# A change to a kernel

A Trainium2 kernel in Tile. Each change is traced through the code before it is run; then its result is given, and at the end why.

## The inputs

From the reference program:

~~~python
D_MODEL = 1024
BATCH = 1
SEQ = 512
DEPTH = 2
N_MIXERS = 3
POOL_WINDOWS = (2, 4, 8, 16)
POOL_GROUPS = len(POOL_WINDOWS)
POOL_GROUP_DIM = D_MODEL // POOL_GROUPS
SGU_CHUNK = 128
SGU_WIDTH = D_MODEL
SGU_HEAD_DIM = 128
SGU_HEADS = SGU_WIDTH // SGU_HEAD_DIM
MLA_HEADS = 16
MLA_Q_LORA = 256
MLA_KV_LORA = 128
MLA_NOPE = 128
MLA_ROPE = 64
MLA_V = 128
ROPE_THETA = 10000.0
Q_BLOCK = 128
D_FF = 4 * D_MODEL
RMS_EPS = 1e-6
LN_EPS = 1e-5
MAX_POS_OFFSET = 4096
N_POOL_LAYERS = len(range(0, DEPTH, N_MIXERS))
N_SGU_LAYERS = len(range(1, DEPTH, N_MIXERS))
N_MLA_LAYERS = len(range(2, DEPTH, N_MIXERS))
kernel_name = 'hybrid_pool_sgu_mla_decoder'
~~~

The reference program's inputs, by name, type and shape:

~~~text
x: float32 [1, 512, 1024]
c: float32 [1, 1024]
positions: int32 [1, 512]
ada_w: float32 [2, 1024, 6144]
ada_b: float32 [2, 6144]
norm_mix_g: float32 [2, 1024]
norm_mlp_g: float32 [2, 1024]
pool_w: float32 [1, 4, 256, 256]
pool_scale: float32 [1, 1024]
sgu_w_in: float32 [1, 1024, 2048]
sgu_ln_g: float32 [1, 1024]
sgu_ln_b: float32 [1, 1024]
sgu_w_s: float32 [1, 8, 128, 128]
sgu_b_s: float32 [1, 8, 128]
sgu_w_out: float32 [1, 1024, 1024]
mla_w_dq_dkv: float32 [0, 1024, 448]
mla_q_norm_g: float32 [0, 256]
mla_kv_norm_g: float32 [0, 128]
mla_w_uq: float32 [0, 256, 3072]
mla_w_ukv: float32 [0, 128, 4096]
mla_w_o: float32 [0, 2048, 1024]
mlp_w1: float32 [2, 1024, 4096]
mlp_w2: float32 [2, 4096, 1024]
final_g: float32 [1024]
~~~

## The kernel

This version passes the check below.

~~~python
from contextlib import ExitStack
import concourse.bass as bass
import concourse.tile as tile
from concourse import mybir
from concourse._compat import with_exitstack
F32 = mybir.dt.float32
F32R = mybir.dt.float32r
AF = mybir.ActivationFunctionType
ALU = mybir.AluOpType
PSUM = bass.MemoryType.PSUM
PE = mybir.EngineType.PE
P = 128
D = 1024
S = 512
KD = D // P
NT = S // P
HEADS = 8
RMS_EPS = 1e-6
LN_EPS = 1e-5
SWEEP = 7
V_C, V_ADAB, V_MIX, V_MLP, V_N = 0, 8, 104, 120, 136
def c_sc(n, k):
    return 24 * n + 2 * k
def c_sh(n, k):
    return 24 * n + 2 * k + 1
def c_g(n, k):
    return 24 * n + 16 + k
@with_exitstack
def decoder_kernel(ctx: ExitStack, tc: tile.TileContext, xtok, vecs, rows, fgrow, ada0, adag, ada1, pool_w, w1s, w1, w2, w_v, w_u, w_o, wsT, lnp, bs, out):
    nc = tc.nc
    V, A, G, T = nc.vector, nc.scalar, nc.gpsimd, nc.tensor
    ctx.enter_context(tc.manual_schedule(engines={PE}))
    cp = ctx.enter_context(tc.tile_pool(name="cp", bufs=1))
    w4 = ctx.enter_context(tc.tile_pool(name="w4", bufs=3))
    wts = ctx.enter_context(tc.tile_pool(name="wts", bufs=5))
    sm = ctx.enter_context(tc.tile_pool(name="sm", bufs=3))
    ps = ctx.enter_context(tc.tile_pool(name="ps", bufs=4, space=PSUM))
    xz = ctx.enter_context(tc.tile_pool(name="xz", bufs=4, space=PSUM))
    ALL = slice(None)
    def f32(t):
        return t.bitcast(F32)
    def bank(name, pool=None):
        pool = pool or ps
        return pool.tile([P, S], F32, name=name, tag="mm" if pool is ps else "xz")
    vec = cp.tile([P, V_N], F32, name="vec")
    nc.sync.dma_start(vec, vecs)
    ones = cp.tile([P, P], F32, name="ones")
    V.memset(ones, 1.0)
    ident = cp.tile([P, P], F32, name="ident")
    G.memset(ident, 0.0)
    G.affine_select(out=ident, in_=ident, compare_op=ALU.not_equal, fill=1.0, base=0, pattern=[[-1, P]], channel_multiplier=1)
    mhalf = cp.tile([P, 4], F32, name="mhalf")
    G.memset(mhalf, -0.5)
    cb = cp.tile([P, D], F32, name="cb")
    mods = [cp.tile([P, 48], F32, name=f"mods{i}") for i in range(2)]
    scl = [[cp.tile([P, KD], F32, name=f"scl{i}{n}") for n in range(2)] for i in range(2)]
    x = cp.tile([P, NT, D], F32, name="x")
    hh = cp.tile([P, KD, S], F32R, name="hh")
    hl = cp.tile([P, KD, S], F32R, name="hl")
    gb = cp.tile([P, D], F32, name="gb")
    def mod(i, c):
        return mods[i][:, c : c + 1]
    def raw4(src):
        r = w4.tile([P, D], F32, name="raw", tag="w4")
        nc.sync.dma_start(r, src)
        return r
    def split(r):
        h = wts.tile([P, D], F32R, name="wh", tag="wh")
        l = wts.tile([P, D], F32R, name="wl", tag="wl")
        A.activation(h, r, AF.Copy)
        V.tensor_tensor(l, r, f32(h), ALU.subtract)
        return h, l
    def cut(hl_, *ix):
        return hl_[0][ix], hl_[1][ix]
    def mm3(o, w, m, first, last, **kw):
        (wh, wl), (mh, ml) = w, m
        T.matmul(o, wl, mh, start=first, stop=False, **kw)
        T.matmul(o, wh, ml, start=False, stop=False, **kw)
        T.matmul(o, wh, mh, start=False, stop=last, **kw)
    def finish_mods(i, b, pm):
        V.tensor_tensor(mods[i][:, 2 * b : 2 * b + 2], pm, vec[:, V_ADAB + 48 * i + 2 * b : V_ADAB + 48 * i + 2 * b + 2], ALU.add)
        n, q = divmod(b, 12)
        if q < 8:
            g0 = (V_MIX, V_MLP)[n] + 8 * i + q
            V.scalar_tensor_tensor(scl[i][n][:, q : q + 1], mod(i, 2 * b), 1.0, vec[:, g0 : g0 + 1], ALU.add, ALU.mult)
    pmv = {}
    def ada_tile(i, t, src, get):
        r = get()
        nc.sync.dma_start(r, src)
        b, j = divmod(t, 2)
        if j == 0:
            pmv[i, b] = sm.tile([P, 2], F32, name="pmv", tag="pmv")
        V.scalar_tensor_tensor(r, r, 1.0, cb, ALU.mult, ALU.mult, accum_out=pmv[i, b][:, j : j + 1])
        if j == 1:
            finish_mods(i, b, pmv.pop((i, b)))
    def get4():
        return w4.tile([P, D], F32, name="ada", tag="w4")
    def spread_cols(cols):
        dg = w4.tile([P, KD, P], F32, name="dg", tag="w4")
        for k in range(KD):
            G.tensor_scalar(dg[:, k], ident, cols[:, k : k + 1], None, ALU.mult)
        for n in range(2):
            po = bank("pb")
            T.matmul(po, ones, dg[:, 4 * n : 4 * n + 4], start=True, stop=True)
            A.activation(gb[:, S * n : S * n + S], po, AF.Copy)
    def rsqrt(src, mul, eps, n):
        v = sm.tile([P, n], F32, name="rv", tag=f"rv{n}")
        V.tensor_scalar(v, src, mul, eps, ALU.mult, ALU.add)
        r = sm.tile([P, n], F32, name="rr", tag=f"rr{n}")
        G.tensor_tensor(r, v, mhalf[:, 0:n], ALU.pow)
        t = sm.tile([P, n], F32, name="rt", tag=f"rt{n}")
        V.scalar_tensor_tensor(t, v, -0.5, r, ALU.mult, ALU.mult)
        V.tensor_tensor(t, t, r, ALU.mult)
        V.scalar_tensor_tensor(r, t, 1.5, r, ALU.add, ALU.mult)
        return r
    with tc.tile_pool(name="st", bufs=1) as st, tc.tile_pool(name="st2", bufs=2) as st2:
        row = st.tile([P, 3 * D], F32, name="row")
        nc.sync.dma_start(row[0:1], rows)
        for t in range(NT):
            nc.sync.dma_start(x[:, t], xtok[t])
        W = P + 16
        edge = st.tile([P, 16], F32, name="edge")
        for t in range(16):
            G.memset(edge[:, t : t + 1], 1.0 / (t + 1))
        band = []
        for g in range(4):
            win = 2 << g
            pm = st.tile([P, 2, W], F32, name=f"band{g}")
            G.memset(pm, 1.0 / win)
            G.tensor_copy(pm[:, 0, : win - 1], edge[:, : win - 1])
            for n in range(2):
                m = pm[:, n]
                G.affine_select(out=m, in_=m, compare_op=ALU.is_ge, fill=0.0, base=0, pattern=[[1, W]], channel_multiplier=-1)
                G.affine_select(out=m, in_=m, compare_op=ALU.is_ge, fill=0.0, base=win - 1, pattern=[[-1, W]], channel_multiplier=1)
                G.tensor_tensor(m[:, 0:P], m[:, 0:P], ident, ALU.subtract)
            band.append(pm)
        ca = st.tile([P, KD], F32, name="ca")
        A.activation(ca, vec[:, V_C : V_C + KD], AF.Silu)
        for n in range(2):
            pc = bank("pc")
            T.matmul(pc, ones[0:1, :], row[0:1, S * n : S * n + S], start=True, stop=True)
            A.activation(cb[:, S * n : S * n + S], pc, AF.Silu)
        cab = st.tile([P, KD, P], F32, name="cab")
        for k in range(KD):
            A.activation(cab[:, k], ones, AF.Copy, scale=ca[:, k : k + 1])
        psb = st.tile([P, D], F32, name="psb")
        for n in range(2):
            pc = bank("pc")
            T.matmul(pc, ones[0:1, :], row[0:1, 2 * D + S * n : 2 * D + S * n + S], start=True, stop=True)
            A.activation(psb[:, S * n : S * n + S], pc, AF.Copy)
        slots = [(w4, "w4")] * 3 + [(wts, "wh"), (wts, "wl")] * 5
        nslot = [0]
        def get_any():
            pool, tag = slots[nslot[0] % len(slots)]
            nslot[0] += 1
            return pool.tile([P, D], F32, name="ada", tag=tag)
        def ada(n, k):
            for j in range(2):
                ada_tile(0, 24 * n + 2 * k + j, ada0[16 * n + 2 * k + j], get_any)
        ss = cp.tile([P, NT], F32, name="ss")
        sq = st.tile([P, D], F32, name="sq")
        for t in range(NT):
            A.activation(sq, x[:, t], AF.Square, accum_out=ss[:, t : t + 1])
        rt = rsqrt(ss, 1.0 / D, RMS_EPS, NT)
        xn = [st.tile([P, D], F32, name=f"xn{t}") for t in range(NT)]
        for t in range(NT):
            A.activation(xn[t], x[:, t], AF.Copy, scale=rt[:, t : t + 1])
        pw = st.tile([P, KD, 256], F32, name="pw")
        b0 = st.tile([P, KD], F32, name="b0")
        xf = st.tile([P, KD, S], F32, name="xf")
        ssg = st.tile([P, NT, 4], F32, name="ssg")
        def window(k):
            po = bank("pq")
            c = slice(P * k, P * k + P)
            for t in range(NT):
                n = P if t == NT - 1 else W
                T.matmul(po[:, P * t : P * t + n], xn[t][:, c], band[k // 2][:, 1 if t else 0, 0:n], start=(t == 0), stop=(t == NT - 1), skip_group_check=True)
            return po
        def gains(g):
            po = bank("pg")
            for j in range(2):
                r = get_any().rearrange("p (k c) -> p k c", k=KD)
                nc.sync.dma_start(r, adag[2 * g + j])
                o = po[:, P * j : P * j + P]
                for k in range(KD):
                    T.matmul(o, cab[:, k], r[:, k], start=(k == 0), stop=False)
                c0 = D + 256 * g + P * j
                T.matmul(o, ones[0:1, :], row[0:1, c0 : c0 + P], start=False, stop=True)
            gp = st2.tile([P, 256], F32, name="gp", tag="gp")
            V.tensor_tensor(gp, po[:, 0:256], psb[:, 256 * g : 256 * g + 256], ALU.mult)
            c = slice(2 * g, 2 * g + 2)
            V.tensor_tensor(pw[:, c], pw[:, c], gp.unsqueeze(1).to_broadcast([P, 2, 256]), ALU.mult)
        def group(g):
            win = 2 << g
            ks = 2 * g, 2 * g + 1
            bg, sh = b0[:, 2 * g : 2 * g + 2], mods[0][:, 4 * g + 1 : 4 * g + 4 : 2]
            V.tensor_scalar(bg, sh, float(win), 1.0 / win, ALU.mult, ALU.mult)
            V.tensor_tensor(bg, bg, sh, ALU.subtract)
            pd = []
            for k in ks:
                p = st2.tile([P, S], F32, name="pd", tag=f"pd{k % 2}")
                A.activation(p, win_of.pop(k), AF.Identity, bias=b0[:, k : k + 1], scale=scl[0][0][:, k : k + 1])
                pd.append(p)
            po = [bank("po", xz) for _ in range(NT)]
            for j in range(2):
                for t in range(NT):
                    T.matmul(po[t][:, 0:256], pd[j][:, P * t : P * t + P], pw[:, 2 * g + j], start=(j == 0), stop=(j == 1))
            c = slice(256 * g, 256 * g + 256)
            for t in range(NT):
                V.tensor_tensor(x[:, t, c], x[:, t, c], po[t][:, 0:256], ALU.add)
                A.activation(sq[:, 0:256], x[:, t, c], AF.Square, accum_out=ssg[:, t, g : g + 1])
        def feature_major(g):
            for k in (2 * g, 2 * g + 1):
                px = bank("px")
                for t in range(NT):
                    T.transpose(px[:, P * t : P * t + P], x[:, t, P * k : P * k + P], ident)
                A.activation(xf[:, k], px, AF.Copy)
        win_of = {}
        for g in range(4):
            ada(0, 2 * g)
            ada(0, 2 * g + 1)
            if g == 0:
                nc.sync.dma_start(pw, pool_w)
            for k in (2 * g, 2 * g + 1):
                win_of[k] = window(k)
            gains(g)
            if g:
                feature_major(g - 1)
            group(g)
        feature_major(3)
        s4 = cp.tile([P, NT], F32, name="s4")
        V.tensor_reduce(s4, ssg, mybir.AxisListType.X, ALU.add)
        r4 = rsqrt(s4, 1.0 / D, RMS_EPS, NT)
        diag = st.tile([P, NT, P], F32, name="diag")
        V.tensor_tensor(diag, ident.unsqueeze(1).to_broadcast([P, NT, P]), r4.unsqueeze(2).to_broadcast([P, NT, P]), ALU.mult)
        rb = bank("rb", xz)
        T.matmul(rb, ones, diag, start=True, stop=True)
        def norm_fm(k):
            t = st2.tile([P, S], F32, name="ht", tag="ht")
            V.scalar_tensor_tensor(t, xf[:, k], scl[0][1][:, k : k + 1], rb, ALU.mult, ALU.mult)
            A.activation(hh[:, k], t, AF.Identity, bias=mod(0, c_sh(1, k)))
            V.scalar_tensor_tensor(hl[:, k], t, mod(0, c_sh(1, k)), f32(hh[:, k]), ALU.add, ALU.subtract)
        def sweep_w(k):
            r = w4.tile([P, D], F32, name="raw", tag="w4")
            nc.sync.dma_start(r[:, 0 : P * SWEEP], w1s[k])
            h = wts.tile([P, D], F32R, name="wh", tag="wh")
            l = wts.tile([P, D], F32R, name="wl", tag="wl")
            c = slice(0, P * SWEEP)
            A.activation(h[:, c], r[:, c], AF.Copy)
            V.tensor_tensor(l[:, c], r[:, c], f32(h)[:, c], ALU.subtract)
            return h, l
        sweep = [bank("po") for _ in range(4)] + [bank("po", xz) for _ in range(SWEEP - 4)]
        for k in range(KD):
            ada(1, k)
            wk = sweep_w(k)
            norm_fm(k)
            for f in range(SWEEP):
                mm3(sweep[f], cut(wk, ALL, slice(P * f, P * f + P)), (hh[:, k], hl[:, k]), k == 0, k == KD - 1)
    def mlp(i, first, extra, last):
        with (
            tc.tile_pool(name="gq", bufs=3) as gq,
            tc.tile_pool(name="su", bufs=1) as su,
            tc.tile_pool(name="op", bufs=2) as op,
            tc.tile_pool(name="w2p", bufs=3) as w2p,
            tc.tile_pool(name="yp", bufs=1) as yp,
        ):
            y = yp.tile([P, NT, D], F32, name="y")
            g = {}
            def put(f, po):
                c, q = divmod(f, 8)
                j, p = divmod(q, 4)
                if p == 0:
                    g[c, j] = gq.tile([P, 4, S], F32, name="g", tag="g")
                t = g[c, j][:, p]
                A.activation(t, po, AF.Relu)
                A.activation(t, t, AF.Square)
            def quad(c, r, j):
                return g[c, j].rearrange("p a (h r t) -> p a h r t", h=2, r=2)[:, :, :, r]
            def f_prep(u):
                c, f = u
                return split(raw4(w1[i, 8 * c + f]))
            def f_run(u, w):
                c, f = u
                po = bank("po")
                wv = w[0].rearrange("p (k c) -> p k c", k=KD), w[1].rearrange("p (k c) -> p k c", k=KD)
                for k in range(KD):
                    mm3(po, cut(wv, ALL, k), (hh[:, k], hl[:, k]), k == 0, k == KD - 1)
                put(8 * c + f, po)
            held = {}
            def b_of(c, r, n):
                t = w2p.tile([P, 4, S], F32, name="b", tag="b")
                nc.sync.dma_start(t, w2[i, c, r, n])
                return t
            def p_prep(u):
                c, m = u
                H = held
                def s_tile(name):
                    return su.tile([P, 4, 2, P], F32, name=name, tag=name)
                if m == 1:
                    wb = H["b11"] = b_of(c, 0, 0)
                    a = quad(c, 0, 0)
                elif m == 5:
                    H["b12"] = b_of(c, 0, 1)
                    wb = H["t"] = H.pop("b11")
                    V.tensor_tensor(wb, H["b12"], wb, ALU.subtract)
                    a = H["s"] = s_tile("s")
                    V.tensor_tensor(a, quad(c, 1, 0), quad(c, 1, 1), ALU.add)
                elif m == 6:
                    H["b22"] = b_of(c, 1, 1)
                    wb = H["t"]
                    V.tensor_tensor(wb, H["b22"], wb, ALU.subtract)
                    a = H["s"]
                    V.tensor_tensor(a, a, quad(c, 0, 0), ALU.subtract)
                    H["u"] = s_tile("u")
                    V.tensor_tensor(H["u"], quad(c, 0, 0), quad(c, 1, 0), ALU.subtract)
                elif m == 3:
                    wb = H["b22"]
                    a = H["s"]
                    V.tensor_tensor(a, quad(c, 0, 1), a, ALU.subtract)
                elif m == 7:
                    wb = H.pop("b12")
                    V.tensor_tensor(wb, H.pop("b22"), wb, ALU.subtract)
                    a = H.pop("u")
                    H.pop("s")
                elif m == 2:
                    wb = H["b21"] = b_of(c, 1, 0)
                    a = quad(c, 0, 1)
                else:
                    wb = H.pop("t")
                    V.tensor_tensor(wb, H.pop("b21"), wb, ALU.subtract)
                    a = quad(c, 1, 1)
                oh = op.tile([P, 4, 2, P], F32R, name="oh", tag="oh")
                ol = op.tile([P, 4, 2, P], F32R, name="ol", tag="ol")
                A.activation(oh, a, AF.Copy)
                V.tensor_tensor(ol, a, f32(oh), ALU.subtract)
                w = [split(wb[:, 2 * q : 2 * q + 2].rearrange("p a b -> p (a b)")) for q in range(2)]
                return (oh, ol), w
            X, Z = {}, {}
            TAKES = {1: (0, 0), 5: (1, 1), 6: (0, 1), 3: (0, 1), 7: (1, 1), 2: (0, 0), 4: (1, 0)}
            LAST = {2: (0, 0), 3: (0, 1), 7: (1, 1), 4: (1, 0)}
            seen = set()
            def p_run(u, ready, halves=(0, 1)):
                c, m = u
                o, w = ready
                banks = X if m in (1, 6, 7, 4) else Z
                first, fin = m in (1, 5, 2), m in (4, 3, 2)
                if first:
                    for hf in halves:
                        banks[hf] = bank("pm", xz)
                for p in range(4):
                    wv = cut(w[p // 2], ALL, slice(S * (p % 2), S * (p % 2) + S))
                    for hf in halves:
                        mm3(banks[hf], cut(o, ALL, p, hf), wv, first and p == 0, fin and p == 3, skip_group_check=True)
                for hf in halves:
                    r, dh = TAKES[m]
                    t = 2 * hf + r
                    yt = y[:, t, S * dh : S * dh + S]
                    if (t, dh) in seen:
                        V.tensor_tensor(yt, yt, banks[hf], ALU.add)
                    else:
                        seen.add((t, dh))
                        A.activation(yt, banks[hf], AF.Copy)
                    if c == 3 and LAST.get(m) == (r, dh):
                        last(t, dh, yt)
            done = first(put)
            units = [("f", (0, f)) for f in range(done, 8)]
            for c in range(4):
                fs = [("f", (c + 1, f)) for f in range(8)] if c < 3 else []
                units += fs[0:2]
                fs = fs[2:]
                for m in (1, 5, 6, 3, 7, 2, 4):
                    units.append(("p", (c, m)))
                    if fs:
                        units.append(fs.pop(0))
            prep = {"f": f_prep, "p": p_prep}
            ready = {}
            extra = list(extra)
            due, at = len(extra) / (len(units) - 6), 0
            for n, (kind, u) in enumerate(units):
                for m in range(n, min(n + 3, len(units))):
                    if m not in ready:
                        ready[m] = prep[units[m][0]](units[m][1])
                while at < len(extra) and at < due * (n + 1):
                    extra[at]()
                    at += 1
                if kind == "f":
                    f_run(u, ready[n])
                elif n < len(units) - 2:
                    p_run(u, ready[n])
                elif n == len(units) - 2:
                    for hf in range(2):
                        for k in (n, n + 1):
                            p_run(units[k][1], ready[k], (hf,))
    sums = {}
    def gated(t, dh, src):
        tmp = sm.tile([P, S], F32, name="tmp", tag="tmp")
        c = slice(S * dh, S * dh + S)
        V.tensor_tensor(tmp, src, gb[:, c], ALU.mult)
        V.tensor_tensor(x[:, t, c], x[:, t, c], tmp, ALU.add)
        if t not in sums:
            sums[t] = sm.tile([P, 2], F32, name="sums", tag=f"sums{t}", bufs=1)
        A.activation(tmp, x[:, t, c], AF.Square, accum_out=sums[t][:, dh : dh + 1])
    def rms(t):
        s = sums.pop(t)
        s1 = sm.tile([P, 1], F32, name="s1", tag="s1")
        V.tensor_tensor(s1, s[:, 0:1], s[:, 1:2], ALU.add)
        return rsqrt(s1, 1.0 / D, RMS_EPS, 1)
    def normed(hf, i, n):
        xs = []
        for r in range(2):
            t = w4.tile([P, D], F32, name="xs", tag="w4")
            A.activation(t, x[:, 2 * hf + r], AF.Copy, scale=rms(2 * hf + r))
            xs.append(t)
        c = slice(256 * hf, 256 * hf + 256)
        for k in range(0, KD, 2):
            px = bank("px")
            for q in range(2):
                for r in range(2):
                    T.transpose(px[:, 256 * q + P * r : 256 * q + P * r + P], xs[r][:, P * (k + q) : P * (k + q) + P], ident)
            tt = sm.tile([P, 2, 256], F32, name="tt", tag="tmp")
            for q in range(2):
                a, b = scl[i][n][:, k + q : k + q + 1], mod(i, c_sh(n, k + q))
                if q:
                    A.activation(tt[:, q], px[:, 256:512], AF.Identity, bias=b, scale=a)
                else:
                    V.tensor_scalar(tt[:, q], px[:, 0:256], a, b, ALU.mult, ALU.add)
            A.activation(hh[:, k : k + 2, c], tt, AF.Copy)
            V.tensor_tensor(hl[:, k : k + 2, c], tt, f32(hh[:, k : k + 2, c]), ALU.subtract)
    def first0(put):
        for f in range(SWEEP):
            put(f, sweep[f])
        return SWEEP
    ex = [lambda q=q: ada_tile(0, 40 + q, ada1[q], get4) for q in range(8)]
    ex += [lambda: spread_cols(mods[0][:, c_g(1, 0) : c_g(1, 0) + KD])]
    ex += [lambda q=q: ada_tile(1, q, ada1[8 + q], get4) for q in range(24)]
    mlp(0, first0, ex, gated)
    tok = [slice(P * t, P * t + P) for t in range(NT)]
    def blocks(src):
        w = [split(raw4(src[q].rearrange("p a b -> p (a b)"))) for q in range(4)]
        return lambda k: cut(w[k // 2], ALL, slice(S * (k % 2), S * (k % 2) + S))
    with (
        tc.tile_pool(name="vp", bufs=1) as vp,
        tc.tile_pool(name="up", bufs=8) as up,
        tc.tile_pool(name="gp", bufs=8) as gp,
    ):
        vt = [vp.tile([P, 2, S], F32, name=f"v{t}") for t in range(NT)]
        lnt = vp.tile([P, 2, D], F32, name="lnt")
        wb = vp.tile([P, 2, HEADS, P], F32, name="wsbs")
        nc.sync.dma_start(lnt, lnp.rearrange("(o a b) -> o a b", o=1, a=2).to_broadcast([P, 2, D]))
        nc.sync.dma_start(wb[:, 0], wsT)
        nc.sync.dma_start(wb[:, 1], bs.rearrange("(o a b) -> o a b", o=1, a=HEADS).to_broadcast([P, HEADS, P]))
        G.affine_select(
            out=wb[:, 0], in_=wb[:, 0], compare_op=ALU.is_ge, fill=0.0, base=0, pattern=[[0, HEADS], [1, P]], channel_multiplier=-1
        )
        for ch in range(2):
            wv = blocks(w_v[ch])
            for hf in range(2):
                if ch == 0:
                    normed(hf, 1, 0)
                ts = (2 * hf, 2 * hf + 1)
                pos = {t: bank("po", xz) for t in ts}
                for k in range(KD):
                    for t in ts:
                        mm3(pos[t], (hh[:, k, tok[t]], hl[:, k, tok[t]]), wv(k), k == 0, k == KD - 1)
                for t in ts:
                    A.activation(vt[t][:, ch], pos[t], AF.Gelu)
        for t in range(NT):
            v = vt[t]
            stt = sm.tile([P, 2, V.BN_STATS_DIM], F32, name="stt", tag="stt")
            for ch in range(2):
                V.bn_stats(stt[:, ch, :], v[:, ch])
            ag = sm.tile([P, V.BN_AGGR_DIM], F32, name="ag", tag="ag")
            V.bn_aggr(ag, stt)
            r = rsqrt(ag[:, 1:2], 1.0, LN_EPS, 1)
            V.tensor_scalar(v, v, ag[:, 0:1], r, ALU.subtract, ALU.mult)
            for n, op in ((0, ALU.mult), (1, ALU.add)):
                V.tensor_tensor(v, v, lnt[:, n].rearrange("p (a b) -> p a b", a=2), op)
        u, gt, wu = {}, {}, {}
        ex = [lambda: spread_cols(mods[1][:, c_g(0, 0) : c_g(0, 0) + KD])]
        ex += [lambda q=q: ada_tile(1, q, ada1[8 + q], get4) for q in range(24, 40)]
        def do_u(n):
            for q in range(n, min(n + 2, KD)):
                if q not in wu:
                    wu[q] = split(raw4(w_u[q]))
            po = bank("po")
            wv = wu[n][0].rearrange("p (k c) -> p k c", k=KD), wu[n][1].rearrange("p (k c) -> p k c", k=KD)
            for k in range(KD):
                mm3(po, cut(wv, ALL, k), (hh[:, k], hl[:, k]), k == 0, k == KD - 1)
            u[n] = up.tile([P, S], F32, name="u", tag="u")
            A.activation(u[n], po, AF.Gelu)
            for _ in range(3):
                if ex:
                    ex.pop(0)()
        def do_mix(hd):
            po = bank("po", xz)
            ch, c0 = hd // 4, P * (hd % 4)
            for t in range(NT):
                T.matmul(po[:, tok[t]], vt[t][:, ch, c0 : c0 + P], wb[:, 0, hd], start=True, stop=True)
            p4 = po.rearrange("p (a b) -> p a b", a=4)
            V.tensor_tensor(p4, p4, wb[:, 1, hd, :].unsqueeze(1).to_broadcast([P, 4, P]), ALU.add)
            V.tensor_tensor(u[hd], po, u[hd], ALU.mult)
            h = gp.tile([P, S], F32R, name="gth", tag="gth")
            l = gp.tile([P, S], F32R, name="gtl", tag="gtl")
            A.activation(h, u[hd], AF.Copy)
            V.tensor_tensor(l, u[hd], f32(h), ALU.subtract)
            gt[hd] = h, l
        for op in "u0 u1 u2 u3 m0 u4 m1 m2 u5 m3 m4 u6 m5 u7 m6 m7".split():
            (do_u if op[0] == "u" else do_mix)(int(op[1]))
        for dh in range(2):
            wo = blocks(w_o[dh])
            for t in range(NT):
                po = bank("po", xz)
                for k in range(KD):
                    mm3(po, cut(gt[k], ALL, tok[t]), wo(k), k == 0, k == KD - 1)
                gated(t, dh, po)
    def first1(put):
        n = 4
        wf = [split(raw4(w1[1, f])) for f in range(n)]
        wf = [(h.rearrange("p (k c) -> p k c", k=KD), l.rearrange("p (k c) -> p k c", k=KD)) for h, l in wf]
        pos = [bank("po", xz) for _ in range(n)]
        for hf in range(2):
            normed(hf, 1, 1)
            c = slice(256 * hf, 256 * hf + 256)
            for k in range(KD):
                for f in range(n):
                    mm3(pos[f][:, c], cut(wf[f], ALL, k), (hh[:, k, c], hl[:, k, c]), k == 0, k == KD - 1)
        for f in range(n):
            put(f, pos[f])
        return n
    fgb = []
    def load_fg():
        fgb.append(w4.tile([P, D], F32, name="fgb", tag="w4"))
        nc.sync.dma_start(fgb[0], fgrow.rearrange("(o a) -> o a", o=1).to_broadcast([P, D]))
    ex = [lambda q=q: ada_tile(1, 40 + q, ada1[48 + q], get4) for q in range(8)]
    ex += [lambda: spread_cols(mods[1][:, c_g(1, 0) : c_g(1, 0) + KD]), load_fg]
    def last1(t, dh, yt):
        gated(t, dh, yt)
        if dh == 0:
            r = rms(t)
            for n in range(2):
                c = slice(S * n, S * n + S)
                V.scalar_tensor_tensor(x[:, t, c], x[:, t, c], r, fgb[0][:, c], ALU.mult, ALU.mult)
                nc.sync.dma_start(out[t, :, n], x[:, t, c])
    mlp(1, first1, ex, last1)
def _ada_columns():
    tiles = []
    for n in range(2):
        sh, sc, g = (8 * (3 * n + m) for m in range(3))
        for k in range(KD):
            tiles += [sc + k, sh + k]
        tiles += [g + k for k in range(KD)]
    return tiles
def _lay_out(inp):
    import numpy as np
    def f(name):
        return np.asarray(inp[name], dtype=np.float32)
    def cols(v):
        return v.reshape(-1, P).T
    def fmajor(w, ct):
        return w.reshape(KD, P, -1, ct).transpose(2, 1, 0, 3).reshape(-1, P, KD * ct)
    def halves(w):
        return w.reshape(4, 2, P, 2, S).transpose(3, 0, 2, 1, 4)
    order = _ada_columns()
    d = {}
    d["xtok"] = f("x")[0].reshape(NT, P, D)
    adab = f("ada_b").reshape(2, 48, P)[:, order]
    d["vecs"] = np.concatenate([cols(v) for v in (f("c"), adab, f("norm_mix_g"), f("norm_mlp_g"))], axis=1)
    d["rows"] = np.concatenate([f("c")[0], adab[0, 16:24].reshape(-1), f("pool_scale")[0]])[None]
    d["fgrow"] = f("final_g")
    aw = f("ada_w").reshape(2, D, 48, P)[:, :, order]
    v0 = aw[0].transpose(1, 2, 0)
    d["ada0"] = np.concatenate([v0[0:16], v0[24:40]])
    d["adag"] = aw[0][:, 16:24].reshape(KD, P, 8, P).transpose(2, 1, 0, 3)
    d["ada1"] = np.concatenate([v0[40:48], aw[1].transpose(1, 2, 0)])
    d["pool_w"] = f("pool_w")[0].reshape(8, P, 256).transpose(1, 0, 2)
    w1 = f("mlp_w1")
    d["w1s"] = w1[0].reshape(KD, P, -1)[:, :, 0 : P * SWEEP]
    d["w1"] = np.stack([fmajor(w, P) for w in w1])
    d["w2"] = f("mlp_w2").reshape(2, 4, 2, 4, P, 2, S).transpose(0, 1, 2, 5, 4, 3, 6)
    win = f("sgu_w_in")[0]
    d["w_v"] = halves(win[:, D:])
    d["w_u"] = fmajor(win[:, :D], P)
    d["w_o"] = halves(f("sgu_w_out")[0])
    d["wsT"] = f("sgu_w_s")[0].transpose(2, 0, 1)
    d["lnp"] = np.concatenate([f("sgu_ln_g")[0], f("sgu_ln_b")[0]])
    d["bs"] = f("sgu_b_s")[0].reshape(-1)
    return {k: np.ascontiguousarray(v) for k, v in d.items()}
def kernel(**inputs):
    import concourse.bacc as _bacc
    from concourse.bass_utils import run_bass_kernel_spmd as _run
    nc = _bacc.Bacc("TRN2", target_bir_lowering=False, num_devices=1)
    arrays, args = {}, []
    for name, a in _lay_out(inputs).items():
        arrays[f"in_{name}"] = a
        args.append(nc.dram_tensor(f"in_{name}", a.shape, mybir.dt.from_np(a.dtype), kind="ExternalInput").ap())
    args.append(nc.dram_tensor("out_0", (4, P, 2, S), F32, kind="ExternalOutput").ap())
    with tile.TileContext(nc) as tc:
        decoder_kernel(tc, *args)
    r = _run(nc, [arrays], core_ids=[0])
    o = r.results[0]["out_0"]
    return o.reshape(1, S, D)
~~~

## The check

Each version is built for the chip and then run in the instruction-level simulator with its race detector on. The run must end, and the outputs must be finite and agree with the reference within bounds. A version can fail by a data race, a semaphore race, a deadlock, NaN or inf, wrong values, a read of memory that it has not written, or a refusal by the build. The simulator fills memory that was never written with NaN and refuses most reads of bytes that still belong to an earlier tile. Tile gives a tile its slot at its first write; tiles of one tag take their slots in the order in which the code first writes them, while other ready work may be reordered; a deadlock over slots is found when the kernel is built.

## Change 1, to the kernel above

~~~diff
--- before.py
+++ after.py
@@ -18,6 +18,8 @@
 RMS_EPS = 1e-6
 LN_EPS = 1e-5
 SWEEP = 7
+LATE = 5
+PAD = 16
 V_C, V_ADAB, V_MIX, V_MLP, V_N = 0, 8, 104, 120, 136
 def c_sc(n, k):
     return 24 * n + 2 * k
@@ -26,7 +28,7 @@
 def c_g(n, k):
     return 24 * n + 16 + k
 @with_exitstack
-def decoder_kernel(ctx: ExitStack, tc: tile.TileContext, xtok, vecs, rows, fgrow, ada0, adag, ada1, pool_w, w1s, w1, w2, w_v, w_u, w_o, wsT, lnp, bs, out):
+def decoder_kernel(ctx: ExitStack, tc: tile.TileContext, xtok, vecs, rows, fgrow, ada0, adag, ada1, pool_w, w1s, w1, w2, w2e, w_v, w_u, w_o, wsT, lnp, bs, out):
     nc = tc.nc
     V, A, G, T = nc.vector, nc.scalar, nc.gpsimd, nc.tensor
     ctx.enter_context(tc.manual_schedule(engines={PE}))
@@ -37,6 +39,7 @@
     ps = ctx.enter_context(tc.tile_pool(name="ps", bufs=4, space=PSUM))
     xz = ctx.enter_context(tc.tile_pool(name="xz", bufs=4, space=PSUM))
     ALL = slice(None)
+    tok = [slice(P * t, P * t + P) for t in range(NT)]
     def f32(t):
         return t.bitcast(F32)
     def bank(name, pool=None):
@@ -64,9 +67,12 @@
         r = w4.tile([P, D], F32, name="raw", tag="w4")
         nc.sync.dma_start(r, src)
         return r
+    def wtile(tag, dt=F32R):
+        return wts.tile([P, D + PAD], dt, name=tag, tag=tag)[:, 0:D]
+    def wpair():
+        return wtile("wh"), wtile("wl")
     def split(r):
-        h = wts.tile([P, D], F32R, name="wh", tag="wh")
-        l = wts.tile([P, D], F32R, name="wl", tag="wl")
+        h, l = wpair()
         A.activation(h, r, AF.Copy)
         V.tensor_tensor(l, r, f32(h), ALU.subtract)
         return h, l
@@ -153,7 +159,7 @@
         def get_any():
             pool, tag = slots[nslot[0] % len(slots)]
             nslot[0] += 1
-            return pool.tile([P, D], F32, name="ada", tag=tag)
+            return pool.tile([P, D], F32, name="ada", tag=tag) if pool is w4 else wtile(tag, F32)
         def ada(n, k):
             for j in range(2):
                 ada_tile(0, 24 * n + 2 * k + j, ada0[16 * n + 2 * k + j], get_any)
@@ -177,7 +183,7 @@
                 T.matmul(po[:, P * t : P * t + n], xn[t][:, c], band[k // 2][:, 1 if t else 0, 0:n], start=(t == 0), stop=(t == NT - 1), skip_group_check=True)
             return po
         def gains(g):
-            po = bank("pg")
+            po = bank("pg", xz)
             for j in range(2):
                 r = get_any().rearrange("p (k c) -> p k c", k=KD)
                 nc.sync.dma_start(r, adag[2 * g + j])
@@ -190,44 +196,44 @@
             V.tensor_tensor(gp, po[:, 0:256], psb[:, 256 * g : 256 * g + 256], ALU.mult)
             c = slice(2 * g, 2 * g + 2)
             V.tensor_tensor(pw[:, c], pw[:, c], gp.unsqueeze(1).to_broadcast([P, 2, 256]), ALU.mult)
-        def group(g):
+        pds = {}
+        def pooled(g):
             win = 2 << g
-            ks = 2 * g, 2 * g + 1
             bg, sh = b0[:, 2 * g : 2 * g + 2], mods[0][:, 4 * g + 1 : 4 * g + 4 : 2]
             V.tensor_scalar(bg, sh, float(win), 1.0 / win, ALU.mult, ALU.mult)
             V.tensor_tensor(bg, bg, sh, ALU.subtract)
-            pd = []
-            for k in ks:
-                p = st2.tile([P, S], F32, name="pd", tag=f"pd{k % 2}")
-                A.activation(p, win_of.pop(k), AF.Identity, bias=b0[:, k : k + 1], scale=scl[0][0][:, k : k + 1])
-                pd.append(p)
-            po = [bank("po", xz) for _ in range(NT)]
-            for j in range(2):
-                for t in range(NT):
-                    T.matmul(po[t][:, 0:256], pd[j][:, P * t : P * t + P], pw[:, 2 * g + j], start=(j == 0), stop=(j == 1))
+            for k in (2 * g, 2 * g + 1):
+                pds[k] = st2.tile([P, S], F32, name="pd", tag=f"pd{k % 2}")
+                A.activation(pds[k], window(k), AF.Identity, bias=b0[:, k : k + 1], scale=scl[0][0][:, k : k + 1])
+        def group(g):
             c = slice(256 * g, 256 * g + 256)
-            for t in range(NT):
-                V.tensor_tensor(x[:, t, c], x[:, t, c], po[t][:, 0:256], ALU.add)
-                A.activation(sq[:, 0:256], x[:, t, c], AF.Square, accum_out=ssg[:, t, g : g + 1])
+            for h in range(2):
+                po = bank("po", xz).rearrange("p (t c) -> p t c", t=2)
+                for q in range(2):
+                    t = 2 * h + q
+                    for j in range(2):
+                        T.matmul(po[:, q], pds[2 * g + j][:, P * t : P * t + P], pw[:, 2 * g + j], start=(j == 0), stop=(j == 1))
+                V.tensor_tensor(x[:, 2 * h : 2 * h + 2, c], x[:, 2 * h : 2 * h + 2, c], po, ALU.add)
+                for t in (2 * h, 2 * h + 1):
+                    A.activation(sq[:, 0:256], x[:, t, c], AF.Square, accum_out=ssg[:, t, g : g + 1])
         def feature_major(g):
             for k in (2 * g, 2 * g + 1):
                 px = bank("px")
                 for t in range(NT):
                     T.transpose(px[:, P * t : P * t + P], x[:, t, P * k : P * k + P], ident)
                 A.activation(xf[:, k], px, AF.Copy)
-        win_of = {}
-        for g in range(4):
-            ada(0, 2 * g)
-            ada(0, 2 * g + 1)
-            if g == 0:
-                nc.sync.dma_start(pw, pool_w)
-            for k in (2 * g, 2 * g + 1):
-                win_of[k] = window(k)
-            gains(g)
-            if g:
-                feature_major(g - 1)
-            group(g)
-        feature_major(3)
+        for g in range(6):
+            if g < 4:
+                ada(0, 2 * g)
+                ada(0, 2 * g + 1)
+                if g == 0:
+                    nc.sync.dma_start(pw, pool_w)
+                pooled(g)
+                gains(g)
+            if 1 <= g < 5:
+                group(g - 1)
+            if g >= 2:
+                feature_major(g - 2)
         s4 = cp.tile([P, NT], F32, name="s4")
         V.tensor_reduce(s4, ssg, mybir.AxisListType.X, ALU.add)
         r4 = rsqrt(s4, 1.0 / D, RMS_EPS, NT)
@@ -243,8 +249,7 @@
         def sweep_w(k):
             r = w4.tile([P, D], F32, name="raw", tag="w4")
             nc.sync.dma_start(r[:, 0 : P * SWEEP], w1s[k])
-            h = wts.tile([P, D], F32R, name="wh", tag="wh")
-            l = wts.tile([P, D], F32R, name="wl", tag="wl")
+            h, l = wpair()
             c = slice(0, P * SWEEP)
             A.activation(h[:, c], r[:, c], AF.Copy)
             V.tensor_tensor(l[:, c], r[:, c], f32(h)[:, c], ALU.subtract)
@@ -256,7 +261,7 @@
             norm_fm(k)
             for f in range(SWEEP):
                 mm3(sweep[f], cut(wk, ALL, slice(P * f, P * f + P)), (hh[:, k], hl[:, k]), k == 0, k == KD - 1)
-    def mlp(i, first, extra, last):
+    def mlp(i, first, extra, last, ending):
         with (
             tc.tile_pool(name="gq", bufs=3) as gq,
             tc.tile_pool(name="su", bufs=1) as su,
@@ -339,7 +344,8 @@
             TAKES = {1: (0, 0), 5: (1, 1), 6: (0, 1), 3: (0, 1), 7: (1, 1), 2: (0, 0), 4: (1, 0)}
             LAST = {2: (0, 0), 3: (0, 1), 7: (1, 1), 4: (1, 0)}
             seen = set()
-            def p_run(u, ready, halves=(0, 1)):
+            def p_run(u, ready):
+                halves = (0, 1)
                 c, m = u
                 o, w = ready
                 banks = X if m in (1, 6, 7, 4) else Z
@@ -360,22 +366,53 @@
                     else:
                         seen.add((t, dh))
                         A.activation(yt, banks[hf], AF.Copy)
-                    if c == 3 and LAST.get(m) == (r, dh):
-                        last(t, dh, yt)
+                    if c == 2 and LAST.get(m) == (r, dh):
+                        V.tensor_tensor(yt, yt, gb[:, S * dh : S * dh + S], ALU.mult)
+                        V.tensor_tensor(x[:, t, S * dh : S * dh + S], x[:, t, S * dh : S * dh + S], yt, ALU.add)
+            wq = {}
+            def q_prep(u):
+                dh, t = u
+                if t == 0:
+                    wq[dh] = [split(raw4(w2e[i, dh, q].rearrange("p a b -> p (a b)"))) for q in range(4)]
+                if dh:
+                    return kept[t]
+                if t < 2:
+                    oh = op.tile([P, KD, P], F32R, name="qh", tag="oh")
+                    ol = op.tile([P, KD, P], F32R, name="ql", tag="ol")
+                else:
+                    o = w2p.tile([P, 2, KD, P], F32R, name="qo", tag="b")
+                    oh, ol = o[:, 0], o[:, 1]
+                for j in range(2):
+                    a, k = g[3, j][:, :, tok[t]], slice(4 * j, 4 * j + 4)
+                    A.activation(oh[:, k], a, AF.Copy)
+                    V.tensor_tensor(ol[:, k], a, f32(oh[:, k]), ALU.subtract)
+                kept[t] = oh, ol
+                return kept[t]
+            kept = {}
+            def q_run(u, o):
+                dh, t = u
+                po = bank("pm", xz)
+                for k in range(KD):
+                    mm3(po, cut(o, ALL, k), cut(wq[dh][k // 2], ALL, slice(S * (k % 2), S * (k % 2) + S)), k == 0, k == KD - 1)
+                last(t, dh, po)
+                if dh and t == 2:
+                    ending()
             done = first(put)
             units = [("f", (0, f)) for f in range(done, 8)]
-            for c in range(4):
-                fs = [("f", (c + 1, f)) for f in range(8)] if c < 3 else []
+            for c in range(3):
+                fs = [("f", (c + 1, f)) for f in range(8)]
                 units += fs[0:2]
                 fs = fs[2:]
                 for m in (1, 5, 6, 3, 7, 2, 4):
                     units.append(("p", (c, m)))
                     if fs:
                         units.append(fs.pop(0))
-            prep = {"f": f_prep, "p": p_prep}
+            units += [("q", (dh, t)) for dh in range(2) for t in range(NT)]
+            prep = {"f": f_prep, "p": p_prep, "q": q_prep}
+            run = {"f": f_run, "p": p_run, "q": q_run}
             ready = {}
             extra = list(extra)
-            due, at = len(extra) / (len(units) - 6), 0
+            due, at = max(0.4, len(extra) / (len(units) - 6)), 0
             for n, (kind, u) in enumerate(units):
                 for m in range(n, min(n + 3, len(units))):
                     if m not in ready:
@@ -383,14 +420,7 @@
                 while at < len(extra) and at < due * (n + 1):
                     extra[at]()
                     at += 1
-                if kind == "f":
-                    f_run(u, ready[n])
-                elif n < len(units) - 2:
-                    p_run(u, ready[n])
-                elif n == len(units) - 2:
-                    for hf in range(2):
-                        for k in (n, n + 1):
-                            p_run(units[k][1], ready[k], (hf,))
+                run[kind](u, ready[n])
     sums = {}
     def gated(t, dh, src):
         tmp = sm.tile([P, S], F32, name="tmp", tag="tmp")
@@ -433,8 +463,7 @@
     ex = [lambda q=q: ada_tile(0, 40 + q, ada1[q], get4) for q in range(8)]
     ex += [lambda: spread_cols(mods[0][:, c_g(1, 0) : c_g(1, 0) + KD])]
     ex += [lambda q=q: ada_tile(1, q, ada1[8 + q], get4) for q in range(24)]
-    mlp(0, first0, ex, gated)
-    tok = [slice(P * t, P * t + P) for t in range(NT)]
+    mlp(0, first0, ex, gated, lambda: normed(0, 1, 0))
     def blocks(src):
         w = [split(raw4(src[q].rearrange("p a b -> p (a b)"))) for q in range(4)]
         return lambda k: cut(w[k // 2], ALL, slice(S * (k % 2), S * (k % 2) + S))
@@ -455,13 +484,13 @@
         for ch in range(2):
             wv = blocks(w_v[ch])
             for hf in range(2):
-                if ch == 0:
-                    normed(hf, 1, 0)
                 ts = (2 * hf, 2 * hf + 1)
                 pos = {t: bank("po", xz) for t in ts}
                 for k in range(KD):
                     for t in ts:
                         mm3(pos[t], (hh[:, k, tok[t]], hl[:, k, tok[t]]), wv(k), k == 0, k == KD - 1)
+                    if k == LATE and (ch, hf) == (0, 0):
+                        normed(1, 1, 0)
                 for t in ts:
                     A.activation(vt[t][:, ch], pos[t], AF.Gelu)
         for t in range(NT):
@@ -513,17 +542,20 @@
                 for k in range(KD):
                     mm3(po, cut(gt[k], ALL, tok[t]), wo(k), k == 0, k == KD - 1)
                 gated(t, dh, po)
+                if dh == 1 and t == 2:
+                    normed(0, 1, 1)
     def first1(put):
         n = 4
         wf = [split(raw4(w1[1, f])) for f in range(n)]
         wf = [(h.rearrange("p (k c) -> p k c", k=KD), l.rearrange("p (k c) -> p k c", k=KD)) for h, l in wf]
         pos = [bank("po", xz) for _ in range(n)]
         for hf in range(2):
-            normed(hf, 1, 1)
             c = slice(256 * hf, 256 * hf + 256)
             for k in range(KD):
                 for f in range(n):
                     mm3(pos[f][:, c], cut(wf[f], ALL, k), (hh[:, k, c], hl[:, k, c]), k == 0, k == KD - 1)
+                if k == LATE and hf == 0:
+                    normed(1, 1, 1)
         for f in range(n):
             put(f, pos[f])
         return n
@@ -535,13 +567,13 @@
     ex += [lambda: spread_cols(mods[1][:, c_g(1, 0) : c_g(1, 0) + KD]), load_fg]
     def last1(t, dh, yt):
         gated(t, dh, yt)
-        if dh == 0:
+        if dh == 1:
             r = rms(t)
             for n in range(2):
                 c = slice(S * n, S * n + S)
                 V.scalar_tensor_tensor(x[:, t, c], x[:, t, c], r, fgb[0][:, c], ALU.mult, ALU.mult)
                 nc.sync.dma_start(out[t, :, n], x[:, t, c])
-    mlp(1, first1, ex, last1)
+    mlp(1, first1, ex, last1, lambda: None)
 def _ada_columns():
     tiles = []
     for n in range(2):
@@ -576,7 +608,9 @@
     w1 = f("mlp_w1")
     d["w1s"] = w1[0].reshape(KD, P, -1)[:, :, 0 : P * SWEEP]
     d["w1"] = np.stack([fmajor(w, P) for w in w1])
-    d["w2"] = f("mlp_w2").reshape(2, 4, 2, 4, P, 2, S).transpose(0, 1, 2, 5, 4, 3, 6)
+    w2 = f("mlp_w2").reshape(2, 4, 2, 4, P, 2, S)
+    d["w2"] = w2[:, 0:3].transpose(0, 1, 2, 5, 4, 3, 6)
+    d["w2e"] = np.stack([halves(w[3 * D :]) for w in f("mlp_w2")])
     win = f("sgu_w_in")[0]
     d["w_v"] = halves(win[:, D:])
     d["w_u"] = fmajor(win[:, :D], P)
~~~

### Trace

1. Hunks in order.
- Constants `LATE`, `PAD`, an argument `w2e`, and `tok` moved to the top.
- `wtile`/`wpair`: tags "wh"/"wl", shape [P, 1040], sliced to 1024.
- `get_any` uses `wtile`; `gains` takes its bank from `xz`.
- `group` is split into `pooled` and `group`; two token tiles share one `xz` bank, and the loop runs to 6.
- `mlp` gains `ending`; `p_run` adds into `x` at c == 2.
- New `q_prep`/`q_run`: tags "oh", "ol", "b", four weight splits, `g[3, j]`.
- The unit list is now three `p` chunks plus eight `q` units; `due` has a floor of 0.4.
- The split-half tail is removed; `normed` calls move.
- `last1` finishes at dh == 1; the host gives `w2` with three chunks, and `w2e`.

2. Space. "wh"/"wl" grow by 64 bytes × 10 = 640 bytes.
- `cp` is about 59,472, `w4` 12,288, `wts` 41,600, `sm` about 7,700.
- The mlp pools are 24,576 + 8,192 + 16,384 + 24,576 + 16,384 = 90,112.
- The sum is about 211,200 against about 208 KiB. It fits, narrowly.

3. Do two groups in one bank of `group` destroy each other? For q = 0, j = 0 starts and j = 1 stops; then q = 1 starts. The Trainium skill's PSUM page says that a first matmul clears bits over the bank, not data, and q = 0 adds nothing afterwards. Columns 0-255 keep their sums. `po` is [P, 2, 256], matching `x[:, 2h:2h+2, c]`. Closed.

4. Pooling order. At g = 0: `pooled(0)`, `gains(0)`. At g = 1: `pooled(1)`, `gains(1)`, `group(0)`. At g = 5: only `feature_major(3)`. "pd0" and "pd1" have two buffers each. `pooled(2)` reuses the `pds` of group 0, whose matmuls precede it in PE order. `gains(g)` scales `pw` before `group(g)`, one trip later. `feature_major(g-2)` follows `group(g-2)`, issued the trip before. Closed.

5. Host layout. `halves(w[3*D:])` gives (dh, q, P, 2, S) with row block k = 2q + a, and `q_run` takes `wq[dh][k // 2]` at column S·(k % 2). `oh[:, k]` with k = 4j + p comes from `g[3, j][:, p]`, feature block 8·3 + 4j + p. They agree.

6. Unit list for `mlp(0)`, done = 7. Index 0 is f(0,7). Each c adds two `f`, then p1 f2 p5 f3 p6 f4 p3 f5 p7 f6 p2 f7 p4: 15 units. So c = 0 is 1-15, c = 1 is 16-30, c = 2 is 31-45. The end reads 43 = p(2,2), 44 = f(3,7), 45 = p(2,4), 46 = q(0,0), up to 53 = q(1,3).

7. Slots at the seam. At n = 44, units 44, 45 and 46 hold 1 + 2 + 4 = 7 "wh" tiles against 5. Does this deadlock? The two splits beyond the five slots wait for f(3,7) and for p(2,4), whose weights were allocated earlier. PE runs 44 and 45 before 46, and the extras at n = 44-46 are `ada_tile` calls that PE does not need for those runs. `spread_cols`, extra 8, comes at n = 11 (due = 33/48 = 0.6875), far from the seam. At n = 48, `wq[1]` waits for q(0,3), earlier in PE order. No cycle from these tags.

8. Slots of `g`: three buffers. `g[3,1]` is first written by f(3,4), index 38, in a slot freed when p(2,6) was prepared: m = 6 is the last reader of `g[2,0]`. Thus it has a slot. `q` tiles t = 0, 1 take "oh" after p(2,2) and p(2,4); t = 2, 3 take "b". These resolve in order.

9. Who writes what `q_prep` reads? It reads `a = g[3, j][:, :, tok[t]]` for j = 0, 1, all four blocks p. `put(f, po)` for f = 31 gives c = 3, q = 7, j = 1, p = 3, so `g[3,1][:, 3]` is written only inside `f_run` of f(3,7), index 44.

10. When is q(0,0) prepared? `for m in range(n, min(n + 3, len(units)))` runs before `run[kind](u, ready[n])`. At n = 43, m reaches 45. At n = 44, m = 46: `q_prep((0, 0))` is issued, and only then `f_run` of unit 44. So in code order `A.activation(oh[:, 4:8], a, AF.Copy)` with `a = g[3,1][:, :, 0:128]` comes before the first write of `g[3,1][:, 3]`.

11. Could an older write or the scheduler close this? Tile derives dependencies from the order in which accesses are traced: here the read comes first, so the later `A.activation(t, po, AF.Relu)` becomes a write after a read and is held behind it. Blocks p = 0, 1, 2 were put at indices 38, 40 and 42 and are sound. Block p = 3 of this tile has no earlier writer; the slot's bytes there are those of an earlier `g` tile (`g[2,0]`, by step 8). The following `V.tensor_tensor(ol[:, k], a, ...)` reads the same bytes.

12. Did the old code have this distance? p(c,m) at m = 1 reads only `quad(c, 0, 0)`, j = 0, and two `f` units of the next chunk stand between f(c,7) and its successor. The `q` units have only p(2,4) between f(3,7) and q(0,0), one unit short of the lookahead. q(0,1), prepared at n = 45, is after `f_run(44)` and sound.

13. Remaining places. `gb` used at c == 2 is written by the extra at n = 11, before it. `ending` calls `normed(0, 1, 0)` after q(1,2), when the sums of t = 0, 1 are complete and no `f` unit still needs `hh`. In the `LATE` call, `normed(1, 1, 0)` writes columns 256-511, not read by hf = 0. `mods[1]` shift columns for mixer 1 come from 24 extras finished by n = 46. `mlp(1)` has the same tail, so the same early read.

14. Forecast: the read in step 10 is fixed by code order on every schedule. It touches bytes this tile has not yet been given, in a slot last used by another tile, which the simulator refuses. No build refusal or slot cycle was found ahead of it. The expected failure is that read, in the first MLP.

Verdict before the run: it reads memory that it has not written, or goes out of bounds (chance of passing: 4 in 100).

### Result

The version read memory that it had not written, or went out of bounds.

~~~text
RuntimeError: Attempt to read data for sbuf tensor g_2526 (id: 390) accessed memory that's potentially conflicting with
  - g_1640 (line 278, id: 259)
~~~

## Trying a fix

Steps 9 and 10 found this: g_2526 is likely `g[3, 1]`, whose block p = 3 `q_prep((0, 0))` reads too early; g_1640, the conflicting tile, is likely step 8's `g[2, 0]`. A repair must place another unit between f(3,7) and q(0,0).

~~~diff
--- before.py
+++ after.py
@@ -402,6 +402,7 @@
             for c in range(3):
                 fs = [("f", (c + 1, f)) for f in range(8)]
-                units += fs[0:2]
-                fs = fs[2:]
+                lead = 3 if c == 2 else 2
+                units += fs[0:lead]
+                fs = fs[lead:]
                 for m in (1, 5, 6, 3, 7, 2, 4):
                     units.append(("p", (c, m)))
~~~

f(3,7) moves to index 43, and q(0,0), still 46, is prepared at n = 44, after that run; `mlp(1)` gains the same distance. f(3,4) at 37 still follows the preparation of p(2,6) at n = 36. Units 44 to 46 now want 8 "wh" tiles against 5, but the surplus waits only for earlier PE runs. No space is added. The chief risk is a fault in the later q units, hidden until now. Chance of passing: 82 in 100.

The patched version passed the check.

The pass bears the cause out, though the patched version was not run on a chip. That the second MLP had the same early read follows from the code alone, since the message reports one read. It cures the fault: `put` for f(3,7) now precedes the read in code order. In exchange, p(2,2) and p(2,4) now stand without an `f` unit between them. The sentence before the run that a repair "must place another unit" there was too strict: preparing q(0,0) one trip later, at n = 45, would also put its read after the write. Which chunks the message's two tiles belong to stays likely, not shown.

## Why change 1 failed

Rule, from the code: `ready[m] = prep[units[m][0]](units[m][1])` prepares units n to n+2 before `run[kind](u, ready[n])`. A unit whose preparation reads what another unit's run writes must therefore sit at least three places after it.

Before the change the last chunk was safe by its order of reads: m = 1 read only `quad(c, 0, 0)`, and m = 5, the first reader of j = 1, came one unit later.

A chip would be harmed: the traced order places the read before the write, so the last feature block of token tile 0 would be stale in both dh passes through `kept`.

The trace in hindsight. The forecast was right. Step 10 decided it, with step 9 naming the writer; the indices 43 to 46 recount correctly.

Step 12 is false in part: "two `f` units of the next chunk stand between f(c,7) and its successor". For c = 3 there are none: the original order is f(3,7) 44, p(2,4) 45, p(3,1) 46, p(3,5) 47. What protected it is that m = 1 does not read j = 1, and m = 5 is prepared at n = 45, after the run of f(3,7).

Step 2 rests on an estimate for `sm` and on padding not worked out; the result settles that space did not refuse the build. A deadlock over slots is found when the kernel is built, so a run that reached this read settles that change 1 had none.

To carry over. When a new kind of unit joins a loop that prepares units ahead of running them, find the last run that writes what its preparation reads, and count whether it lies further back than the lookahead, at the seam between the two kinds above all.
